# A change to a kernel

A Trainium2 kernel in Tile for eight cores. Each change is traced through the code before it is run; then its result is given, and at the end why.

## The inputs

From the reference program:

~~~python
D_MODEL = 1024
BATCH = 1
SEQ = 256
DEPTH = 2
N_MIXERS = 2
N_SUB = 3
EPS = 1e-6
HG_KDIM = 128
HG_HEADS = D_MODEL // HG_KDIM
HG_VDIM = D_MODEL // HG_HEADS
HG_F = HG_HEADS * HG_KDIM
HG_CHUNK = 64
GM_FFN = 6 * D_MODEL
GM_HALF = GM_FFN // 2
GM_GROUPS = 8
GM_GDIM = GM_HALF // GM_GROUPS
GM_CHUNK = 128
D_FF = ((8 * D_MODEL // 3 + 127) // 128) * 128
N_HGRN = (DEPTH + 1) // 2
N_GMLP = DEPTH // 2
kernel_name = "hybrid_hgrn2_gmlp_macaron_adaln"
_drawn_inputs = setup_float32
def setup_float32(seed: int = 0) -> dict:
    key = jax.random.key(0)
    ks = jax.random.split(key, 24)
    f32 = jnp.float32
    def nrm(k, shape, s):
        return s * jax.random.normal(k, shape, f32)
    return {
        "x": nrm(ks[0], (BATCH, SEQ, D_MODEL), 1.0),
        "c": nrm(ks[1], (BATCH, D_MODEL), 1.0),
        "ada_w": nrm(ks[2], (DEPTH, D_MODEL, 3 * N_SUB * D_MODEL), 0.5 * D_MODEL ** -0.5),
        "ada_b": nrm(ks[3], (DEPTH, 3 * N_SUB * D_MODEL), 0.02),
        "norm_pre": 1.0 + nrm(ks[4], (DEPTH, N_SUB, D_MODEL), 0.02),
        "norm_post": 1.0 + nrm(ks[5], (DEPTH, N_SUB, D_MODEL), 0.02),
        "ffn_w_in": nrm(ks[6], (DEPTH, 2, D_MODEL, 2 * D_FF), D_MODEL ** -0.5),
        "ffn_w_out": nrm(ks[7], (DEPTH, 2, D_FF, D_MODEL), D_FF ** -0.5),
        "hg_w_in": nrm(ks[8], (N_HGRN, D_MODEL, 2 * HG_F + 2 * D_MODEL), D_MODEL ** -0.5),
        "hg_w_out": nrm(ks[9], (N_HGRN, D_MODEL, D_MODEL), D_MODEL ** -0.5),
        "hg_out_norm": 1.0 + nrm(ks[10], (N_HGRN, HG_VDIM), 0.02),
        "hg_lb": nrm(ks[11], (DEPTH + 1, HG_F), 0.1),
        "gm_w_in": nrm(ks[12], (N_GMLP, D_MODEL, GM_FFN), D_MODEL ** -0.5),
        "gm_b_in": nrm(ks[13], (N_GMLP, GM_FFN), 0.02),
        "gm_ln_g": 1.0 + nrm(ks[14], (N_GMLP, GM_HALF), 0.02),
        "gm_ln_b": nrm(ks[15], (N_GMLP, GM_HALF), 0.02),
        "gm_w_s": nrm(ks[16], (N_GMLP, GM_GROUPS, GM_CHUNK, GM_CHUNK), GM_CHUNK ** -0.5),
        "gm_b_s": 1.0 + nrm(ks[17], (N_GMLP, GM_GROUPS, GM_CHUNK), 0.02),
        "gm_w_out": nrm(ks[18], (N_GMLP, GM_HALF, D_MODEL), GM_HALF ** -0.5),
    }
def setup_float32(seed=0):
    import zlib
    import numpy as np
    out = dict(_drawn_inputs(seed))
    spreads = {}
    factors = {'norm_pre': 4.254,
     'norm_post': 5.616,
     'hg_out_norm': 7.929,
     'hg_lb': 8.0,
     'gm_b_in': 8.0,
     'gm_ln_g': 8.0,
     'gm_ln_b': 8.0,
     'gm_b_s': 8.0}
    for name, (base, spread) in spreads.items():
        noise = np.random.default_rng([zlib.crc32(name.encode()), seed]).standard_normal(out[name].shape)
        drawn = base * np.exp(spread * noise) if base else spread * noise
        out[name] = __import__('jax').numpy.asarray(drawn.astype(out[name].dtype))
    for name, factor in factors.items():
        out[name] = (out[name] * factor).astype(out[name].dtype)
    return out
def setup_inputs():
    return {k: jnp.asarray(v).astype(jnp.bfloat16) for k, v in setup_float32(0).items()}
~~~

## The kernel

This version passes the check below. Parts that the changes do not touch are left out, as marked.

~~~python
import ml_dtypes
import numpy as np
import concourse.bass as bass
from concourse import mybir
BF = mybir.dt.bfloat16
F32 = mybir.dt.float32
I32 = mybir.dt.int32
ACTF = mybir.ActivationFunctionType
OP = mybir.AluOpType
AX = mybir.AxisListType
ALL = ("core_a", "core_b", "hbm")
EPS = 1e-6
RSQRT_MAGIC = float(0x5F3759DF)
NCH = 8
# ... lines 15 to 20 left out
def input_shard_spec():
    return {
# ... lines 23 to 26 left out
        "hg_lb": (None, ALL),
# ... lines 28 to 33 left out
def _tables():
# ... lines 35 to 37 left out
    G = np.zeros((n, 9, n), np.float32)
    M = np.zeros((n, 8, n), np.float32)
# ... lines 40 to 49 left out
    ident = np.eye(n, dtype=np.float32)
    tri = (s <= t).astype(np.float32)
    stat = (t // 8 == s // 8) / 1024.0
    tab = np.concatenate([ident, tri, stat, G.reshape(n, -1), M.reshape(n, -1)], axis=1)
    return tab.astype(ml_dtypes.bfloat16)
def kernel(tc, ins, outs):
    nc = tc.nc
    x, out = ins["x"], outs[0]
    pid = nc.sync.partition_id()
    tab_d = nc.inline_tensor(_tables(), name="tables")
    E = mybir.EngineType
    pe, act, dve, pool, sp = nc.tensor, nc.scalar, nc.vector, nc.gpsimd, nc.sync
    with (
# ... lines 63 to 66 left out
        tc.psum_pool(name="ps", bufs=1) as pp,
    ):
        a2a = [[xp.tile([128, 2, 8, 64], BF, name=f"a2a{s}{h}") for h in range(2)] for s in range(6)]
        agb = [[xp.tile([128, 8, NCH, 16], BF, name=f"ag{s}{h}") for h in range(2)] for s in range(6)]
        modb = [xp.tile([128, 8, 24], F32, name=f"mod{i}") for i in range(6)]
        ag0 = [xp.tile([128, 8, NCH, 16], BF, name=f"agx{h}") for h in range(2)]
        lnst = [xp.tile([128, 8, 3], F32, name=f"lnst{h}") for h in range(2)]
        shared = [t[:] for p in a2a for t in p] + [t[:] for p in agb for t in p]
        shared += [t[:] for t in modb + ag0 + lnst]
        with (
            tc.collective(replica_groups=[list(range(8))], shared_outs=shared, sems=48) as cc,
            tc.manual_schedule(engines={E.PE, E.Activation, E.DVE, E.Pool, E.SP}),
        ):
            sems = list(cc.sems)
            def send(dst, src, **pat):
                sem = sems.pop()
                inc = cc.remote_dma_broadcast_einops(dst, src, remote_sem=sem, **pat)
                cc.wait_inc(sem, inc, acquire=[dst])
            flow = []
            def bulk(dst, src):
                d = sp.dma_start(out=dst, in_=src)
                if len(flow) >= WINDOW and len(flow) > FREE:
                    tc.add_manual_dep(d.ins, flow[-WINDOW].ins.name, mybir.DependencyInfo(
                        mybir.DependencyClass.Sync, mybir.DependencyReason.DATA), reason="load window")
                flow.append(d)
            ada = {}
            def load_ada(i, eng=None):
                ada[i] = wp.tile([128, 3072], BF, name=f"ada{i}", tag="ada", bufs=3)
                src = ins["ada_w"][i // 3, :, (i % 3) * 3072:(i % 3 + 1) * 3072]
                if eng is not None:
                    eng.dma_start(out=ada[i][:], in_=src)
                else:
                    for k in range(4):
                        bulk(ada[i][:, k * 768:(k + 1) * 768], src[:, k * 768:(k + 1) * 768])
            load_ada(0, act)
# ... lines 102 to 118 stand in the diff
                l, j = i // 2, i % 2
                wi = wp.tile([128, NCH, 2, FF], BF, name=f"wi{i}", tag="wi", bufs=2)
                for k in range(NCH):
                    bulk(wi[:, k], ins["ffn_w_in"][l, j, k * 128:(k + 1) * 128, :]
                         .rearrange("p (a e) -> p a e", a=2)[:, :, bass.ds(pid * FF, FF)])
                w_in[i] = wi
                wo = wp.tile([128, 3, 1024], BF, name=f"wo{i}", tag="wo", bufs=2)
                for k in range(3):
                    for q in range(2):
                        bulk(wo[0:KT[k], k, q * 512:(q + 1) * 512], ins["ffn_w_out"][l, j, k * 128:k * 128 + KT[k], q * 512:(q + 1) * 512])
                w_out[i] = wo
            load_ffn(0)
            load_ada(1)
            sp.dma_start(out=adab[1][:], in_=ins["ada_b"][1].rearrange("(c d) -> c d", d=128))
            onm = cp.tile([128, 1], BF, name="onm")
            sp.dma_start(out=onm[:], in_=ins["hg_out_norm"][0].rearrange("(p o) -> p o", o=1))
            hwi = wp.tile([128, NCH, 4, 128], BF, name="hwi")
            for k in range(NCH):
                bulk(hwi[:, k], ins["hg_w_in"][0, k * 128:(k + 1) * 128, :]
                     .rearrange("p (f e) -> p f e", f=4)[:, :, bass.ds(pid * 128, 128)])
            for q in range(2):
                n = 17 * 64
                bulk(tab[:, 384 + q * n:384 + (q + 1) * n], tab_d[:, 384 + q * n:384 + (q + 1) * n])
            hwo = wp.tile([128, 1024], BF, name="hwo")
            bulk(hwo[:], ins["hg_w_out"][0])
# ... lines 144 to 148 left out
            gwi = wp.tile([128, NCH, 2, GC], BF, name="gwi")
            for k in range(NCH):
                bulk(gwi[:, k], ins["gm_w_in"][0, k * 128:(k + 1) * 128, :]
                     .rearrange("p (a e) -> p a e", a=2)[:, :, bass.ds(pid * GC, GC)])
            gbu = cp.tile([3, 128], BF, name="gbu")
            sp.dma_start(out=gbu[:], in_=ins["gm_b_in"][0, bass.ds(pid * GC, GC)].rearrange("(a b) -> a b", b=128))
            gbv = cp.tile([1, GC], BF, name="gbv")
            sp.dma_start(out=gbv[:], in_=ins["gm_b_in"][:, bass.ds(pid * GC + 8 * GC, GC)])
            glg = cp.tile([128, GC], BF, name="glg")
            sp.dma_start(out=glg[:], in_=ins["gm_ln_g"].broadcast_to([128, GC]))
            glb = cp.tile([1, GC], BF, name="glb")
            sp.dma_start(out=glb[:], in_=ins["gm_ln_b"][:, :])
            gws = cp.tile([128, 128], BF, name="gws")
            sp.dma_start(out=gws[:], in_=ins["gm_w_s"][0, 0])
            gbs = cp.tile([1, 128], BF, name="gbs")
            sp.dma_start(out=gbs[:], in_=ins["gm_b_s"][0])
            gwo = wp.tile([128, 3, 1024], BF, name="gwo")
            for k in range(3):
                for q in range(2):
                    bulk(gwo[:, k, q * 512:(q + 1) * 512], ins["gm_w_out"][0, k * 128:(k + 1) * 128, q * 512:(q + 1) * 512])
            load_ada(5)
            load_ffn(3)
            ident = tab[:, 0:128]
            tri = tab[:, 128:256]
            Gt = tab[:, 384:384 + 9 * 128]
            Mt = tab[:, 384 + 9 * 128:384 + 17 * 128].rearrange("p (l t) -> p l t", t=128)
# ... lines 175 to 179 left out
            dve.memset(epsc[:], EPS)
            nhalf = cp.tile([128, 1], F32, name="nhalf")
            dve.memset(nhalf[:], -0.5)
            def rsqrt(ms, name):
                v = wk.tile([128, 1], F32, name=name + "v")
                dve.tensor_scalar(v[:], ms, EPS, None, OP.add)
                y = wk.tile([128, 1], F32, name=name)
                pool.tensor_tensor(y[:], v[:], nhalf[:], OP.pow)
                return y[:]
            def act_tables(name):
                act.preload_act_table_set(name)
            SILU, LN_EXP, GELU = "silu_and_others", "natural_log_exp_and_others", "gelu_apprx_tanh_and_others"
            identf = cp.tile([128, 128], F32, name="identf")
            statf = cp.tile([128, 128], F32, name="statf")
            act_tables(LN_EXP)
            ce = cp.tile([128, 1], F32, name="ce")
            act.activation(ce[:], c_sb[:], ACTF.Exp, scale=-1.0)
            dve.tensor_scalar(ce[:], ce[:], 1.0, None, OP.add)
            dve.reciprocal(ce[:], ce[:])
            cond = cp.tile([128, 1], BF, name="cond")
# ... lines 200 to 211 stand in the diff
                pe.transpose(ps[:], src, tab[0:rows, 0:rows])
                sb = cp.tile([128, rows], F32, name=name)
                dve.tensor_copy(sb[:], ps[:])
# ... lines 215 to 231 stand in the diff
                ps = pp.tile([128, 2, 128], F32, name="ps_ac", tag="st")
# ... lines 233 to 240 stand in the diff
            ALLROWS = slice(0, 128)
            def row_sq(src, P, name):
                jk = wk.tile([128, 128], BF, name="c_sq")
                ss = wk.tile([128, 1], F32, name=name)
                act.activation(jk[P], src, ACTF.Square, accum_out=ss[P])
                return ss
            def tok_rsqrt(par, ss, P, col, name):
                ps = pp.tile([128, 1], F32, name="ps_st", tag="st")
                pe.matmul(ps[P], statf[P, P], ss[P], start=True, stop=True)
                v = wk.tile([128, 1], F32, name=name + "v")
                dve.tensor_scalar(v[P], ps[P], EPS, None, OP.add)
                y = wk.tile([128, 1], F32, name=name)
                pool.tensor_tensor(y[P], v[P], nhalf[P], OP.pow)
                return y[P]
            h_now = {}
            def publish(s, h, g, hb):
                if g is None:
                    buf = agb[s][h] if s >= 0 else ag0[h]
                    send(buf[:], hb, repeat="R p c t -> S p R c t")
                    for q in range(2):
# ... lines 261 to 271 left out
            adabT = [None, None]
            xres = [cp.tile([128, 128], F32, name=f"xres{h}") for h in range(2)]
            ada_mm(0)
            ss0 = [row_sq(xo[:, h, :], ALLROWS, "c_s0") for h in range(2)]
            prmT = rows_to_cols(prm[:], 96, "prmT")
            adabT[0] = rows_to_cols(adab[0][:], 72, "adabT0")
            r0 = [tok_rsqrt(h, ss0[h], ALLROWS, 0, "r0") for h in range(2)]
            xr, pt0 = [], []
            for h in range(2):
                xr.append(wk.tile([128, 128], BF, name="c_hs"))
                act.activation(xr[h][:], xo[:, h, :], ACTF.Copy, scale=r0[h])
                pt0.append(pp.tile([128, 128], F32, name="ps_pt", tag=f"y{h}"))
                pe.matmul(pt0[h][:], xr[h][:], ident, start=True, stop=True)
            hg_keep = {}
            lb_max = cp.tile([128, 128], F32, name="lb_mx")
            dve.tensor_tensor(lb_max[:], lbn[:, 0, :], lbn[:, 1, :], OP.max)
            dve.tensor_tensor(lb_max[:], lb_max[:], lbn[:, 2, :], OP.max)
            lb_e = cp.tile([128, 3, 128], F32, name="lb_e")
            dve.tensor_tensor(lb_e[:], lbn[:], lb_max[:].unsqueeze(1).broadcast_to([128, 3, 128]), OP.subtract)
            act.activation(lb_e[:], lb_e[:], ACTF.Exp)
            hg_keep["e"] = lb_e
            act_tables(SILU)
            mods_dve(0)
            for h in range(2):
                pt = pt0[h][:].rearrange("p (t c) -> p c t", t=16)
                ha = wk.tile([128, NCH, 16], F32, name="c_xa")
                dve.tensor_tensor(ha[:], pt, bc_ch(coefs[0][0][:, 0, :]), OP.mult)
                hb = wk.tile([128, NCH, 16], BF, name="c_hb")
                dve.tensor_tensor(hb[:], ha[:], bc_ch(coefs[0][1]), OP.add)
                publish(-1, h, None, hb[:])
            mods_bc(0)
            for h in range(2):
                dve.tensor_copy(xres[h][:], xo[:, h, :])
            def emit_out(s, h, lhs, rhs, parts):
                po = [pp.tile([128, 4, 128], F32, name="ps_o", tag=f"o{b}") for b in range(2)]
                src = wk.tile([128, 8, 16, NCH], BF, name="a2a_src")
                n = len(parts)
                def unit(kt):
                    for b in range(2):
                        for d in range(4):
                            pe.matmul(po[b][:, d, :], lhs(kt, b * 4 + d), rhs(kt), start=(kt == 0 and d == 0), stop=(kt == n - 1 and d == 3), skip_group_check=True)
                        if kt < n - 1:
                            continue
                        o_v = po[b][:].rearrange("p c (s t) -> p s t c", t=16)
                        s_v = src[:, :, :, b * 4:b * 4 + 4]
                        act.copy(s_v[:, 0:4], o_v[:, 0:4])
                        dve.tensor_copy(s_v[:, 4:8], o_v[:, 4:8])
                    if kt == n - 1:
                        dst = a2a[s][h][:].rearrange("p g r f -> p (g r f)").rearrange("p (r f) -> p r f", r=8)
                        send(dst, src[:].rearrange("p s t c -> p s (t c)"), rearrange="R p S f -> S p R f")
                return [lambda kt=kt: unit(kt) for kt in range(n)]
            def ffn_units(i, s, h, g):
                hv = h_now[h, g]
                hid = [wk.tile([128, 64], BF, name=f"hid{j}") for j in range(3)]
                pab = [None] * 3
                def w_unit(j, ab):
                    n = KT[j]
# ... lines 329 to 334 stand in the diff
                        return
                    e = wk.tile([128, 64], F32, name="f_e")
                    act.activation(e[0:n, :], p[0:n, 0, :], ACTF.Silu)
                    dve.tensor_tensor(hid[j][0:n, :], e[0:n, :], p[0:n, 1, :], OP.mult)
                st = {}
                def o_unit(kt):
                    if kt == 0:
                        st["po"] = pp.tile([128, NCH, 64], F32, name="ps_o", tag=f"o{g}")
                    po = st["po"]
                    n = KT[kt]
                    for ch in range(NCH):
                        pe.matmul(po[:, ch, :], w_out[i][0:n, kt, ch * 128:(ch + 1) * 128], hid[kt][0:n, :],
                                  start=(kt == 0 and ch == 0), stop=(kt == 2 and ch == NCH - 1), skip_group_check=True)
                    if kt < 2:
                        return
                    src = wk.tile([128, 8, 8, NCH], BF, name="a2a_src")
                    o_v = po[:].rearrange("p c (s t) -> p s t c", t=8)
                    act.copy(src[:, 0:4], o_v[:, 0:4])
                    dve.tensor_copy(src[:, 4:8], o_v[:, 4:8])
                    send(a2a[s][h][:, g], src[:].rearrange("p s t c -> p s (t c)"), rearrange="R p S f -> S p R f")
                units = [lambda j=j, ab=ab: w_unit(j, ab) for j in range(3) for ab in range(2)]
                return units + [lambda kt=kt: o_unit(kt) for kt in range(3)]
            def hg_setup_b():
                e = hg_keep["e"]
                sm = cp.tile([128, 128], F32, name="lb_s")
                dve.tensor_tensor(sm[:], e[:, 0, :], e[:, 1, :], OP.add)
                dve.tensor_tensor(sm[:], sm[:], e[:, 2, :], OP.add)
                dve.reciprocal(sm[:], sm[:])
                lb = cp.tile([128, 128], F32, name="lb_n")
                dve.tensor_tensor(lb[:], e[:, 0, :], sm[:], OP.mult)
                oml = cp.tile([128, 128], F32, name="oml_n")
                dve.tensor_scalar(oml[:], lb[:], -1.0, 1.0, OP.mult, OP.add)
# ... lines 367 to 370 left out
                hg_keep["hl"] = (lb, lbh, lbl)
            def hg_setup_c():
                lb, lbh, lbl = hg_keep["hl"]
                ps = pp.tile([128, 128], F32, name="ps_lb", tag="st")
                pe.matmul(ps[:, 0:1], lbh[:], ident[:, 0:1], start=True, stop=False)
                pe.matmul(ps[:, 0:1], lbl[:], ident[:, 0:1], start=False, stop=True)
                omt = cp.tile([128, 1], F32, name="omt")
                dve.tensor_copy(omt[:], ps[:, 0:1])
                onf = cp.tile([128, 1], F32, name="onf")
                dve.tensor_copy(onf[:], onm[:])
                hg_keep["c"] = (lb, omt, onf)
                adabT[1] = rows_to_cols(adab[1][:], 72, "adabT1")
            def hg_units(s, h):
                hv = lambda k: t["hc"][:, k, :]
                lb, omt, onf = hg_keep["c"]
                t = {}
                def u_hc(g):
                    if g == 0:
                        t["hc"] = wk.tile([128, NCH, 128], BF, name="h_contig")
# ... lines 390 to 395 stand in the diff
                    act.activation(e[:], pfi[:, 0, :], ACTF.Exp, scale=-1.0)
                    dve.tensor_scalar(e[:], e[:], BIG, None, OP.min)
                    r = wk.tile([128, 128], F32, name="hg_r", tag="b7")
                    dve.tensor_tensor(r[:], e[:], lb[:], OP.mult)
                    ln1 = wk.tile([128, 128], F32, name="hg_ln1", tag="f_e")
                    act.activation(ln1[:], e[:], ACTF.Ln, bias=1.0)
                    act.activation(r[:], r[:], ACTF.Ln, bias=1.0)
                    ln = wk.tile([128, 128], F32, name="hg_ln")
                    dve.tensor_tensor(ln[:], r[:], ln1[:], OP.subtract)
                    hi = wk.tile([128, 128], BF, name="hg_hi")
                    dve.tensor_copy(hi[:], ln[:])
                    lo = wk.tile([128, 128], BF, name="hg_lo")
                    dve.tensor_tensor(lo[:], ln[:], hi[:], OP.subtract)
                    v = cp.tile([128, 128], BF, name=f"hg_v{h}")
                    act.copy(v[:], pfi[:, 1, :])
                    t.update(hi=hi, lo=lo, v=v)
                def u_tr(j):
                    if j == 0:
                        t["pq"] = pp.tile([128, 3, 128], F32, name="ps_qfg", tag="ab1")
                        t["e3"] = wk.tile([128, 3, 128], F32, name="hg_e3", tag="b3")
                    pq, e = t["pq"], t["e3"]
                    col = (0, 3, 1)[j]
                    for k in range(NCH):
                        pe.matmul(pq[:, j, :], hwi[:, k, col, :], hv(k), start=(k == 0), stop=(k == NCH - 1))
                    act.activation(e[:, j, :], pq[:, j, :], ACTF.Exp, scale=1.0 if j == 2 else -1.0)
                    if j < 2:
                        return
                    dve.tensor_scalar(e[:], e[:], BIG, None, OP.min)
                    r = wk.tile([128, 3, 128], F32, name="hg_r3", tag="b5")
                    act.activation(r[:], e[:], ACTF.Ln, bias=1.0)
                    act.activation(r[:], r[:], ACTF.Exp, scale=-1.0)
# ... lines 427 to 432 stand in the diff
                            if b == 0:
                                pe.matmul(pa[0][:], w[:], Gt[:, 0:512], start=(q == 0), stop=(q == 1))
                            else:
                                pe.matmul(pa[1][:, 0:3, :], w[:], Gt[:, 512:896], start=(q == 0), stop=False, skip_group_check=True)
                                pe.matmul(pa[1][:, 3, :], w[:], Gt[:, (7 + h) * 128:(8 + h) * 128], start=False, stop=(q == 1), skip_group_check=True)
                        act.activation(Ex[:, b * 4:b * 4 + 4, :], pa[b][:], ACTF.Exp)
                    t["E"] = Ex
                def u_qkg():
                    r, pq = t["r3"], t["pq"]
                    kT = wk.tile([128, 128], BF, name="hg_kT")
                    dve.tensor_scalar(kT[:], r[:, 2, :], omt[:, 0:1], None, OP.mult)
                    qT = wk.tile([128, 128], BF, name="hg_qT")
                    dve.tensor_tensor(qT[:], r[:, 0, :], pq[:, 0, :], OP.mult)
                    gT = wk.tile([128, 128], F32, name="hg_gT")
                    dve.scalar_tensor_tensor(gT[:], pq[:, 1, :], onf[:], r[:, 1, :], OP.mult, OP.mult)
                    t.update(kT=kT, qT=qT, gT=gT)
                def u_sc():
                    Ex = t["E"]
                    qx = wk.tile([128, 8, 128], BF, name="hg_qx", tag="b1")
                    kx = wk.tile([128, 8, 128], BF, name="hg_kx", tag="b4")
                    for b in range(2):
                        sl = slice(b * 4, b * 4 + 4)
                        dve.tensor_tensor(kx[:, sl, :], Ex[:, sl, :], t["kT"][:].unsqueeze(1).broadcast_to([128, 4, 128]), OP.mult)
                        dve.tensor_tensor(qx[:, sl, :], Ex[:, sl, :], t["qT"][:].unsqueeze(1).broadcast_to([128, 4, 128]), OP.mult)
                    t.update(qx=qx, kx=kx)
# ... lines 458 to 463 stand in the diff
                        for j in range(4):
                            l = b * 4 + j
                            if l < 7:
                                pe.matmul(psc[b][:, j, :], kx[:, l, :], qx[:, l, :], start=True, stop=True)
                            else:
                                pe.matmul(psc[b][:, j, :], t["kT"][:], t["qT"][:], start=True, stop=True)
                        dve.tensor_tensor(P[:, b * 4:b * 4 + 4, :], psc[b][:], Mt[:, b * 4:b * 4 + 4, :], OP.mult)
                    if h == 1:
                        pcx = pp.tile([128, 128], F32, name="ps_cx", tag="ab2")
                        pe.matmul(pcx[:], hg_keep["kx"][:, 7, :], qx[:, 7, :], start=True, stop=True)
                        Px = wk.tile([128, 128], BF, name="hg_Px")
                        act.copy(Px[:], pcx[:])
                        t["Px"] = Px
                    t["P"] = P
# ... lines 478 to 483 stand in the diff
                        pe.matmul(po[:], t["v"][:], P[:, l, :], start=(l == 0 and h == 0), stop=(l == 7))
                    osq = wk.tile([128, 128], BF, name="hg_osq")
                    act.activation(osq[:], po[:], ACTF.Square)
                    og = wk.tile([128, 128], F32, name="hg_og", tag="b7")
                    dve.tensor_tensor(og[:], t["gT"][:], po[:], OP.mult)
                    t.update(osq=osq, og=og)
                def u_hn():
                    osq, og = t["osq"], t["og"]
                    pst = pp.tile([128, 128], F32, name="ps_hst", tag="ab2")
                    pe.matmul(pst[:], onesV[:], osq[:], start=True, stop=True)
                    lr = wk.tile([128, 128], F32, name="hg_lr", tag="b6")
                    act.activation(lr[:], pst[:], ACTF.Ln, bias=epsc[:])
                    act.activation(lr[:], lr[:], ACTF.Exp, scale=-0.5)
                    oh = wk.tile([128, 128], BF, name="hg_oh")
                    dve.tensor_tensor(oh[:], og[:], lr[:], OP.mult)
                    t["oh"] = oh
                u = dict(hc0=lambda: u_hc(0), hc1=lambda: u_hc(1), nat=u_nat, q=lambda: u_tr(0), g=lambda: u_tr(1), f=lambda: u_tr(2), arg=u_arg, qkg=u_qkg,
                         sc=u_sc, ho=u_ho, hn=u_hn)
                (u["out"],) = emit_out(
# ... lines 503 to 505 left out
            def gm_setup(i):
                if i == 0:
                    gm["bu"] = rows_to_cols(gbu[:], 3, "gm_bu")
                    ps = pp.tile([128, 128], BF, name="ps_wsT", tag="st")
                    pe.transpose(ps[:], gws[:], ident)
                    wsT = cp.tile([128, 128], BF, name="wsT")
                    dve.tensor_tensor(wsT[:], tri, ps[:], OP.mult)
                    gm["wsT"] = wsT
                    return
                ps2 = pp.tile([1, 128], F32, name="ps_wsum", tag="st")
                pe.matmul(ps2[:], ones1[:, 0:1], gm["wsT"][:], start=True, stop=True)
                wsr = cp.tile([1, 128], F32, name="wsr")
                dve.tensor_copy(wsr[:], ps2[:])
                wsh = cp.tile([1, 128], BF, name="wsh")
                dve.tensor_copy(wsh[:], wsr[:])
                wsl = cp.tile([1, 128], BF, name="wsl")
                dve.tensor_tensor(wsl[:], wsr[:], wsh[:], OP.subtract)
                gm["rows"] = (wsh, wsl)
            def gm_units(s, h):
                hv = lambda k: t["hc"][:, k, :]
                t = {}
                def u_hc(g):
                    if g == 0:
                        t["hc"] = wk.tile([128, NCH, 128], BF, name="h_contig")
# ... lines 530 to 535 stand in the diff
                    vg = wk.tile([128, GC], BF, name="gm_vg", tag="b0")
                    act.activation(vg[:], pv[:], ACTF.Gelu_apprx_tanh)
                    st = wk.tile([128, 6], F32, name="gm_bn")
                    dve.bn_stats(st[:], vg[:])
                    mv = wk.tile([128, 2], F32, name="gm_mv")
                    dve.bn_aggr(mv[:], st[:])
                    tp = wk.tile([128, 3], F32, name="gm_tp")
                    dve.memset(tp[:, 0:1], float(GC))
                    dve.tensor_copy(tp[:, 1:2], mv[:, 0:1])
                    dve.tensor_scalar(tp[:, 2:3], mv[:, 1:2], float(GC), None, OP.mult)
                    send(lnst[h][:], tp[:], repeat="R p f -> S p R f")
                    t["vg"] = vg
                def u_u(j):
                    if j == 0:
                        t["pu"] = pp.tile([128, 3, 128], F32, name="ps_u", tag="ab1")
                        t["uT"] = wk.tile([128, 3, 128], BF, name="gm_uT", tag="b3")
                    pu, uT = t["pu"], t["uT"]
                    for k in range(NCH):
                        pe.matmul(pu[:, j, :], gwi[:, k, 0, j * 128:(j + 1) * 128], hv(k), start=(k == 0), stop=(k == NCH - 1))
                    act.activation(uT[:, j, :], pu[:, j, :], ACTF.Gelu_apprx_tanh, bias=gm["bu"][:, j:j + 1])
# ... lines 556 to 563 left out
                def u_ln():
# ... lines 565 to 568 left out
                    dve.scalar_tensor_tensor(vh[:], t["vg"][:], mv[:, 0:1], glg[:], OP.subtract, OP.mult)
                    wr = wk.tile([128, 128], BF, name="gm_wr")
                    dve.tensor_scalar(wr[:], gm["wsT"][:], rs, None, OP.mult)
                    t.update(vh=vh, wr=wr)
                def u_sp():
                    hid = wk.tile([128, 3, 128], BF, name="gm_hid", tag="b6")
                    for j in range(3):
                        pe.matmul(t["psp"][:, j, :], t["vh"][:, j * 128:(j + 1) * 128], t["wr"][:], start=False, stop=True, skip_group_check=True)
                        dve.tensor_tensor(hid[:, j, :], t["uT"][:, j, :], t["psp"][:, j, :], OP.mult)
                    t["hid"] = hid
                u = dict(hc0=lambda: u_hc(0), hc1=lambda: u_hc(1), v=u_v, u0=lambda: u_u(0), u1=lambda: u_u(1), u2=lambda: u_u(2), b=u_b, ln=u_ln, sp=u_sp)
                o = emit_out(s, h, lambda kt, ch: gwo[:, kt, ch * 128:(ch + 1) * 128], lambda kt: t["hid"][:, kt, :], (128,) * 3)
                u.update(o0=o[0], o1=o[1], o2=o[2])
                return u
            xb = [cp.tile([128, 128], BF, name=f"xb{h}") for h in range(2)]
            def chain_segs(s, h, g, par):
                t = {}
                CT = coefs[s][2]
                P = ALLROWS if g is None else slice(g * 64, g * 64 + 64)
                m = P.stop - P.start
                T = m // 8
                def seg0():
                    if g is None:
                        part = a2a[s][h][:].rearrange("p g r f -> p (g r f)").rearrange("p (r f) -> p r f", r=8)
# ... lines 593 to 598 stand in the diff
                    yc = wk.tile([128, 128], F32, name="c_yc")
# ... lines 600 to 683 stand in the diff
~~~

## The check

Each version is built for the chip and then run in the instruction-level simulator with its race detector on. The run must end, and the outputs must be finite and agree with the reference within bounds. A version can fail by a data race, a semaphore race, a deadlock, NaN or inf, wrong values, a read of memory that it has not written, or a refusal by the build. The simulator fills memory that was never written with NaN and refuses most reads of bytes that still belong to an earlier tile. Tile gives a tile its slot at its first write; tiles of one tag take their slots in the order in which the code first writes them, while other ready work may be reordered; a deadlock over slots is found when the kernel is built. The race detector takes semaphore waits and drains, with what follows from them, as order. Queue order serves between TensorE's matmuls and transposes, except in the row-tile case below; on another engine it does not order a compute instruction's write after an earlier compute instruction's read, whatever the distance. It also counts as data races, when nothing orders them, two engines on one PSUM bank and 32-partition quadrant, reads included; two matmuls from different row tiles of one tiling mode into one bank and quadrant; and two Pool instructions in which different Q7 cores both read or both write the same 16 partitions, the cores being counted from each operand's start partition. A wait on an engine's compute instruction covers its earlier compute instructions. Most reads of SBUF or PSUM bytes last written under another tensor's name are refused, padding included.

## Change 1, to the kernel above

~~~diff
--- before.py
+++ after.py
@@ -102,17 +102,17 @@
             c_sb = cp.tile([128, 1], BF, name="c_sb")
             sp.dma_start(out=c_sb[:], in_=ins["c"][0].rearrange("(p o) -> p o", o=1))
             tab = cp.tile([128, 384 + 17 * 128], BF, name="tab")
-            act.dma_start(out=tab[:, 0:384], in_=tab_d[:, 0:384])
+            sp.dma_start(out=tab[:, 0:384], in_=tab_d[:, 0:384])
             xo = cp.tile([128, 2, 128], BF, name="xo")
             for h in range(2):
                 sp.dma_start(out=xo[:, h, :], in_=x[0, bass.ds(pid * 16 + h * 128, 16), :].rearrange("t (c d) -> (t c) d", d=128))
             prm = cp.tile([96, 128], BF, name="prm")
-            act.dma_start(out=prm[0:48, :], in_=ins["norm_pre"].rearrange("l s (c d) -> (l s c) d", d=128))
-            act.dma_start(out=prm[48:96, :], in_=ins["norm_post"].rearrange("l s (c d) -> (l s c) d", d=128))
+            sp.dma_start(out=prm[0:48, :], in_=ins["norm_pre"].rearrange("l s (c d) -> (l s c) d", d=128))
+            sp.dma_start(out=prm[48:96, :], in_=ins["norm_post"].rearrange("l s (c d) -> (l s c) d", d=128))
             adab = [cp.tile([72, 128], BF, name=f"adab{l}") for l in range(2)]
-            act.dma_start(out=adab[0][:], in_=ins["ada_b"][0].rearrange("(c d) -> c d", d=128))
+            sp.dma_start(out=adab[0][:], in_=ins["ada_b"][0].rearrange("(c d) -> c d", d=128))
             lbn = cp.tile([128, 3, 128], BF, name="lbn")
-            act.dma_start(out=lbn[:], in_=ins["hg_lb"].rearrange("(o a) b -> o a b", o=1).broadcast_to([128, 3, 128]))
+            sp.dma_start(out=lbn[:], in_=ins["hg_lb"].rearrange("(o a) b -> o a b", o=1).broadcast_to([128, 3, 128]))
             w_in = {}
             w_out = {}
             def load_ffn(i):
@@ -200,12 +200,15 @@
             dve.tensor_tensor(cond[:], ce[:], c_sb[:], OP.mult)
             dve.tensor_copy(statf[:], tab[:, 256:384])
             dve.tensor_copy(identf[:], ident)
+            def warm(dst, n):
+                for _ in range(n):
+                    pe.matmul(dst, ident, ident, start=True, stop=True)
             def ada_mm(i):
                 ps = pp.tile([128, 24], F32, name="ps_ada", tag="st")
                 for j in range(24):
                     pe.matmul(ps[:, j:j + 1], ada[i][:, j * 128:(j + 1) * 128], cond[:], start=True, stop=True)
                 sb = wk.tile([128, 24], F32, name="ada_sb")
-                dve.tensor_copy(sb[:], ps[:])
+                act.copy(sb[:], ps[:])
                 send(modb[i][:], sb[:], repeat="R p f -> S p R f")
             def rows_to_cols(src, rows, name):
                 ps = pp.tile([128, rows], BF, name="ps_rt", tag="st")
@@ -215,17 +218,19 @@
                 return sb
             coefs = {}
             def mods_dve(i):
+                eng = dve if i == 0 else pool
+                red = wk.tile([128, 24], F32, name="mods_r")
+                dve.tensor_reduce(red[:], modb[i][:].rearrange("p r j -> p j r"), AX.X, OP.add)
                 m = cp.tile([128, 24], F32, name=f"mods{i}")
-                dve.tensor_reduce(m[:], modb[i][:].rearrange("p r j -> p j r"), AX.X, OP.add)
-                dve.tensor_tensor(m[:], m[:], adabT[i // 3][:, (i % 3) * 24:(i % 3 + 1) * 24], OP.add)
+                eng.tensor_tensor(m[:], red[:], adabT[i // 3][:, (i % 3) * 24:(i % 3 + 1) * 24], OP.add)
                 ac = wk.tile([128, 2, NCH], F32, name="ac")
-                dve.scalar_tensor_tensor(ac[:, 0, :], m[:, 8:16], 1.0, prmT[:, i * 8:i * 8 + 8], OP.add, OP.mult)
-                dve.scalar_tensor_tensor(ac[:, 1, :], m[:, 16:24], 1.0 if i % 3 == 1 else 0.5, prmT[:, 48 + i * 8:56 + i * 8], OP.mult, OP.mult)
+                eng.scalar_tensor_tensor(ac[:, 0, :], m[:, 8:16], 1.0, prmT[:, i * 8:i * 8 + 8], OP.add, OP.mult)
+                eng.scalar_tensor_tensor(ac[:, 1, :], m[:, 16:24], 1.0 if i % 3 == 1 else 0.5, prmT[:, 48 + i * 8:56 + i * 8], OP.mult, OP.mult)
                 coefs[i] = [ac, m[:, 0:8]]
             def mods_bc(i):
                 ac = coefs[i][0]
                 acb = wk.tile([128, 2, 16, NCH], F32, name="acb", tag="acb", bufs=1)
-                dve.tensor_copy(acb[:], ac[:].unsqueeze(2).broadcast_to([128, 2, 16, NCH]))
+                pool.tensor_copy(acb[:], ac[:].unsqueeze(2).broadcast_to([128, 2, 16, NCH]))
                 coefs[i].append(acb)
             def mods_pe(i):
                 acb = coefs[i][2]
@@ -233,8 +238,7 @@
                 for j in range(2):
                     pe.matmul(ps[:, j, :], acb[:, j].rearrange("p t c -> p (t c)"), identf[:], start=True, stop=True)
                 tb = wk.tile([128, 2, 128], F32, name="act")
-                dve.tensor_copy(tb[:, 0, :], ps[:, 0, :])
-                act.copy(tb[:, 1, :], ps[:, 1, :])
+                act.copy(tb[:], ps[:])
                 coefs[i] = (tb[:, 0, :], coefs[i][1], tb[:, 1, :])
             def bc_ch(ap):
                 return ap.unsqueeze(2).broadcast_to([128, NCH, 16])
@@ -329,6 +333,8 @@
                     if ab == 0:
                         pab[j] = pp.tile([128, 2, 64], F32, name="ps_ab", tag=f"ab{j}")
                     p = pab[j]
+                    if j == 0 and ab == 0:
+                        warm(p[:].rearrange("p a t -> p (a t)"), 30 if s == 0 and (h, g) == (0, 0) else 4)
                     for k in range(NCH):
                         pe.matmul(p[0:n, ab, :], w_in[i][:, k, ab, j * 128:j * 128 + n], hv(k), start=(k == 0), stop=(k == NCH - 1))
                     if ab == 0:
@@ -390,6 +396,7 @@
                     contig(s - 1, h, t["hc"], g)
                 def u_nat():
                     pfi = pp.tile([128, 2, 128], F32, name="ps_fi", tag="ab0")
+                    warm(pfi[:, 0, :], 8)
                     for k in range(NCH):
                         pe.matmul(pfi[:], t["hc"][:, k, :], hwi[:, k, 1:3, :], start=(k == 0), stop=(k == NCH - 1))
                     e = wk.tile([128, 128], F32, name="hg_e", tag="b6")
@@ -427,6 +434,7 @@
                     t["r3"] = r
                 def u_arg():
                     pa = [pp.tile([128, 4, 128], F32, name="ps_arg", tag=f"o{b}") for b in range(2)]
+                    warm(pa[0][:, 0, :], 6)
                     Ex = wk.tile([128, 8, 128], BF, name="hg_E", tag="b0")
                     for b in range(2):
                         for q, w in enumerate((t["hi"], t["lo"])):
@@ -458,6 +466,7 @@
                     if h == 0:
                         hg_keep["kx"], hg_keep["v"] = kx, t["v"]
                     psc = [pp.tile([128, 4, 128], F32, name="ps_sc", tag=f"o{b}") for b in range(2)]
+                    warm(psc[0][:, 0, :], 10)
                     P = wk.tile([128, 8, 128], BF, name="hg_P", tag="b2")
                     kx, qx = t["kx"], t["qx"]
                     for b in range(2):
@@ -478,6 +487,7 @@
                 def u_ho():
                     P = t["P"]
                     po = pp.tile([128, 128], F32, name="ps_ho", tag="ab2")
+                    warm(po[:], 8)
                     if h == 1:
                         pe.matmul(po[:], hg_keep["v"][:], t["Px"][:], start=True, stop=False)
                     for l in range(8):
@@ -530,6 +540,7 @@
                     contig(s - 1, h, t["hc"], g)
                 def u_v():
                     pv = pp.tile([128, GC], F32, name="ps_v", tag="ab0")
+                    warm(pv[:, 0:128], 10)
                     for k in range(NCH):
                         pe.matmul(pv[:], t["hc"][:, k, :], gwi[:, k, 1, :], start=(k == 0), stop=False)
                     pe.matmul(pv[:], ones1[0:1, :], gbv[:], start=False, stop=True)
@@ -593,6 +604,7 @@
                     else:
                         part = a2a[s][h][:, g]
                     py = pp.tile([128, 128], F32, name="ps_y", tag=f"y{par}")
+                    warm(py[:], 2)
                     for r in range(8):
                         pe.matmul(py[P], part[:, r, :], ident, start=(r == 0), stop=(r == 7))
                     t["ss"] = row_sq(py[P], P, "c_s1")
@@ -600,84 +612,81 @@
                     dve.tensor_tensor(yc[P], CT[P], py[P], OP.mult)
                     t["yc"] = yc
                 def seg1():
-                    r = tok_rsqrt(par, t["ss"], P, 0, "rp")
+                    t["r"] = tok_rsqrt(par, t["ss"], P, 0, "rp")
+                def seg2():
                     if s == 5:
-                        dve.scalar_tensor_tensor(xb[h][P], t["yc"][P], r, xres[h][P], OP.mult, OP.add)
+                        dve.scalar_tensor_tensor(xb[h][P], t["yc"][P], t["r"], xres[h][P], OP.mult, OP.add)
                         if g != 0:
                             send(agb[s][h][:].rearrange("p r c t -> p r (c t)"), xb[h][:], repeat="R p f -> S p R f")
                         return
-                    dve.scalar_tensor_tensor(xres[h][P], t["yc"][P], r, xres[h][P], OP.mult, OP.add)
+                    dve.scalar_tensor_tensor(xres[h][P], t["yc"][P], t["r"], xres[h][P], OP.mult, OP.add)
                     t["ss"] = row_sq(xres[h][P], P, "c_s2")
                     xa = wk.tile([128, 128], F32, name="c_xa")
-                    dve.tensor_tensor(xa[P], xres[h][P], coefs[s + 1][0][P], OP.mult)
+                    pool.tensor_tensor(xa[P], xres[h][P], coefs[s + 1][0][P], OP.mult)
                     t["xa"] = xa
-                def seg2():
-                    r = tok_rsqrt(par, t["ss"], P, 1, "rq")
+                def seg3():
+                    t["r"] = tok_rsqrt(par, t["ss"], P, 1, "rq")
+                def seg4():
                     hs = wk.tile([128, 128], BF, name="c_hs")
-                    act.activation(hs[P], t["xa"][P], ACTF.Copy, scale=r)
+                    act.activation(hs[P], t["xa"][P], ACTF.Copy, scale=t["r"])
                     t["hs"] = hs
-                def seg3():
+                def seg5():
                     pt = pp.tile([128, m], F32, name="ps_pt", tag=f"y{par}")
                     pe.matmul(pt[:], t["hs"][P], ident[P, P], start=True, stop=True)
                     hb = wk.tile([128, NCH, T], BF, name="c_hb")
                     dve.tensor_tensor(hb[:], pt[:].rearrange("p (t c) -> p c t", t=T),
                                       coefs[s + 1][1].unsqueeze(2).broadcast_to([128, NCH, T]), OP.add)
                     publish(s, h, g, hb[:])
-                return [seg0, seg1, seg2, seg3] if s < 5 else [seg0, seg1]
+                return [seg0, seg1, seg2, seg3, seg4, seg5] if s < 5 else [seg0, seg1, seg2]
             def final(h):
                 src = agb[5][h][:].rearrange("p r c t -> p r (c t)")
                 dst = out[0, h * 128:(h + 1) * 128, :].rearrange("(r t) (c d) -> (t c) r d", t=16, d=128)
                 sp.dma_start(out=dst, in_=src)
             GROUPS = [(0, 0), (0, 1), (1, 0), (1, 1)]
-            def ffn(i, s, extra):
-                chains = {}
+            WHEN = ((1, 5), (2, 0), (2, 3), (2, 5), (2, 8), (3, 1))
+            def ffn(i, s, events):
+                events = list(events)
                 for j, (h, g) in enumerate(GROUPS):
-                    work = list(extra.get(j, ()))
-                    if j >= 1:
-                        work += [(4, chains[j - 1][0]), (8, chains[j - 1][1])]
-                    if j >= 2 and s < 5:
-                        work += [(5, chains[j - 2][2]), (8, chains[j - 2][3])]
                     for n, u in enumerate(ffn_units(i, s, h, g)):
                         u()
-                        for m, f in work:
-                            if m == n:
+                        for b, m, f in events:
+                            if (b, m) == (j, n):
                                 f()
-                    chains[j] = chain_segs(s, h, g, j % 2)
-                return chains
-            def mods_hooks(s):
-                return {0: [(3, lambda: ada_mm(s))], 1: [(1, lambda: mods_dve(s)), (1, lambda: mods_bc(s)), (6, lambda: mods_pe(s))]}
+                    for (b, m), f in zip(WHEN, chain_segs(s, h, g, j % 2)):
+                        events.append((j + b, m, f))
+                    events.sort(key=lambda e: e[:2])
+                return [(b - 4, m, f) for b, m, f in events if b >= 4]
+            def mods_events(s):
+                return [(0, 3, lambda: ada_mm(s)), (1, 4, lambda: mods_dve(s)), (1, 4, lambda: mods_bc(s)), (2, 1, lambda: mods_pe(s))]
             def go(*fs):
                 for f in fs:
                     f()
-            c = ffn(0, 0, {0: [(3, lambda: mods_pe(0)), (6, hg_setup_b), (7, hg_setup_c)],
-                           1: [(5, lambda: ada_mm(1)), (8, lambda: mods_dve(1)), (8, lambda: mods_bc(1)), (8, lambda: mods_pe(1))]})
+            ev = ffn(0, 0, [(0, 3, lambda: mods_pe(0)), (0, 8, hg_setup_b), (1, 2, hg_setup_c), (1, 4, lambda: ada_mm(1)),
+                            (2, 0, lambda: mods_dve(1)), (2, 0, lambda: mods_bc(1)), (2, 3, lambda: mods_pe(1))])
             act_tables(LN_EXP)
             u = hg_units(1, 0)
             w = hg_units(1, 1)
-            go(u["hc0"], c[2][2], u["hc1"], u["nat"], c[3][0], u["q"], c[2][3], u["g"], c[3][1], u["f"], u["arg"], c[3][2], u["qkg"], c[3][3], u["sc"],
+            B2, F1, C2, A3, D2, E2, B3, F2, C3, D3, E3, F3 = [f for _, _, f in ev]
+            go(B2, F1, u["hc0"], C2, D2, A3, u["hc1"], u["nat"], E2, B3, u["q"], F2, u["g"], C3, u["f"], D3, u["arg"], E3, u["qkg"], F3, u["sc"],
                w["hc0"], u["ho"], u["hn"], w["hc1"], w["nat"], w["q"], w["g"], u["out"], w["f"], lambda: ada_mm(2), w["arg"], w["qkg"],
                lambda: mods_dve(2), lambda: mods_bc(2))
             c = chain_segs(1, 0, None, 0)
-            go(c[0], w["sc"], lambda: mods_pe(2), c[1], w["ho"], c[2], w["hn"], c[3], w["out"], lambda: act_tables(SILU))
+            go(c[0], w["sc"], lambda: mods_pe(2), c[1], c[2], w["ho"], c[3], w["hn"], c[4], c[5], w["out"], lambda: act_tables(SILU))
             d = chain_segs(1, 1, None, 1)
-            e = mods_hooks(3)
-            e[0] += [(4, d[0]), (8, d[1])]
-            e[1] += [(5, d[2]), (6, d[3])]
-            c = ffn(1, 2, e)
-            e = mods_hooks(4)
-            e[0] += [(4, c[3][0]), (8, c[3][1]), (5, c[2][2]), (8, c[2][3])]
-            e[1] += [(5, c[3][2]), (8, c[3][3])]
-            e[2] = [(2, lambda: gm_setup(0))]
-            e[3] = [(2, lambda: gm_setup(1))]
-            c = ffn(2, 3, e)
+            ev = [(0, 4, d[0]), (0, 7, d[1]), (1, 1, d[2]), (1, 3, d[3]), (1, 6, d[4]), (1, 8, d[5])]
+            ev = ffn(1, 2, ev + mods_events(3))
+            ev = ffn(2, 3, ev + mods_events(4) + [(2, 4, lambda: gm_setup(0)), (3, 2, lambda: gm_setup(1))])
             act_tables(GELU)
             u = gm_units(4, 0)
             w = gm_units(4, 1)
-            go(u["hc0"], c[2][2], u["hc1"], u["v"], c[2][3], c[3][0], u["u0"], c[3][1], u["u1"], u["u2"], u["b"], c[3][2], u["ln"], c[3][3],
+            B2, F1, C2, A3, D2, E2, B3, F2, C3, D3, E3, F3 = [f for _, _, f in ev]
+            go(B2, F1, u["hc0"], C2, D2, A3, u["hc1"], u["v"], E2, B3, u["u0"], F2, C3, u["u1"], D3, u["u2"], E3, u["b"], F3, u["ln"],
                u["sp"], u["o0"], lambda: ada_mm(5), u["o1"], u["o2"], lambda: mods_dve(5), lambda: mods_bc(5), w["hc0"], w["hc1"], w["v"])
             c = chain_segs(4, 0, None, 0)
-            go(c[0], lambda: mods_pe(5), w["u0"], c[1], w["u1"], w["u2"], w["b"], c[2], w["ln"], c[3], w["sp"],
+            go(c[0], lambda: mods_pe(5), w["u0"], c[1], w["u1"], c[2], w["u2"], c[3], w["b"], c[4], c[5], w["ln"], w["sp"],
                w["o0"], w["o1"], w["o2"], lambda: act_tables(SILU))
             d = chain_segs(4, 1, None, 1)
-            c = ffn(3, 5, {0: [(4, d[0]), (8, d[1])], 1: [(5, d[2]), (6, d[3])], 3: [(8, lambda: final(0))]})
-            go(c[3][0], c[3][1], lambda: final(1))
+            ev = [(0, 4, d[0]), (0, 7, d[1]), (1, 1, d[2]), (1, 3, d[3]), (1, 6, d[4]), (1, 8, d[5])]
+            ev = ffn(3, 5, ev)
+            B2, C2, A3, B3, C3 = [f for _, _, f in ev]
+            go(B2, C2, A3, lambda: final(0), B3, C3, lambda: final(1))
~~~

### Trace

1. Hunks in diff order.
- Loads: five `act.dma_start` calls (`tab`, `prm` twice, `adab[0]`, `lbn`) become `sp.dma_start`.
- `warm(dst, n)` is new; it issues `ident` matmuls into a PSUM slice. The `ada_mm` copy moves from DVE to ACT.
- `mods_dve`: new wk tile `red`. For i > 0 the add and both `scalar_tensor_tensor` go to Pool.
- `mods_bc`: the `acb` copy goes to Pool. `mods_pe`: one ACT copy instead of a DVE and an ACT copy.
- `warm` is called on tags `ab0`, `o0`, `ab2` and `y{par}`.
- `chain_segs`: four segments become six, and `xa` goes to Pool.
- `ffn`: hooks become events keyed (block, unit), with `WHEN` and carry-over; the `go` lists are rewritten.

2. Loads. Same destinations, only another HWDGE queue. Readers wait on the DMA that wrote the tile. Nothing depends on the ACT queue, so this closes.

3. Does `warm` spoil an accumulation? `pe.matmul(dst, ident, ident, start=True, stop=True)` clears the bank's bits and overwrites. In `w_unit` the next matmul has `start=(k == 0)`, so the leftover is overwritten. `u_nat`, `u_v` and seg0 start the same way.
- `u_arg`: `pa[0]` starts with `start=(q == 0)`.
- `u_ho`: with h = 1 the `Px` matmul has `start=True`; with h = 0, l = 0 starts.
- seg0: `warm(py[:], 2)` covers 128 partitions and `py[P]` covers 64 where `g` is 0 or 1. All of them have K = 128, hence one row tile, and TensorE writes land in issue order.
- `w_unit` with j = 0 has n = 128, so the whole tile is valid. Closed.

4. Are the new ACT and Pool operands in legal memory? `act.copy(sb[:], ps[:])` and `act.copy(tb[:], ps[:])` read PSUM, which ScalarE may do. The Pool operands `red`, `adabT`, `prmT`, `m`, `ac`, `acb`, `xres`, `tb` and `xa` are SBUF tiles. Pool never sees PSUM. The Trainium skill does not say whether Pool takes `scalar_tensor_tensor`; its general elementwise use leaves a small doubt.

5. Are the segments ordered right against coefficients and slots? `WHEN` gives chain j seg0 at (j+1,5), seg1 (j+2,0), seg2 (j+2,3), seg3 (j+2,5), seg4 (j+2,8) and seg5 (j+3,1).
- In `ffn(0, 0)`, `mods_pe(1)` at (2,3) and chain 0's seg2 at (2,3) share a key. The sort is stable and `mods_pe(1)` was listed first, so `coefs[1][0]` is the `tb` slice by then.
- Tag `y{par}`: `pt` of chain j at (j+3,1) precedes `py` of chain j+2 at (j+3,5).
- `c_yc` is written at (j+1,5) and last read at (j+2,3), before the next write at (j+2,5). `c_xa`, `c_hs` and the statistics have one live tile each as well.
- `act` has two live tiles at most: coefs s and s+1. No slot cycle appears.

6. Carry-over unpacking. With s < 5, events with b ≥ 4 are chain 1's seg5 (4,1), chain 2's seg1 to seg5, and chain 3's six: 12 names. Sorted: C1's seg5 (4,1) appears as an extra candidate, so the count is 1 + 5 + 6. Chain 2's seg0 is at (3,5) and its seg1 at (4,0). The order is B2 (4,0), F1 (4,1), C2 (4,3), then D2 and A3, both at (4,5).

7. Correction to step 6: D2 was appended before A3, so the stable sort gives B2, F1, C2, D2, A3, E2, B3, F2, C3, D3, E3, F3. At s = 5: chain 2's B and C, then chain 3's A, B, C: five names. Closed.

8. Pool order. Which Pool instructions put different Q7 cores on one 16-partition group? Cores count from the operand's start partition. A full-height instruction serves partitions 64–127 by cores 4–7; one on P = 64:128 serves them by cores 0–3. The Trainium skill's GPSIMD page says consecutive Pool instructions are no barrier between the cores. Every meeting of a full-height instruction and a P = 64:128 one therefore needs a wait chain.

9. First meeting, `ffn(0, 0)`. `mods_bc(1)` at (2,0) is full height. Chain 1 (g = 1) has its `pow` at (3,0). Between them `mods_pe(1)` at (2,3) makes PE wait on the Pool copy. PE's later stat matmul feeds DVE's `v`, and Pool's `pow` waits on `v`. Ordered.

10. Into HGRN: `mods_dve(2)` comes after F3. F3's DVE add waits on PE, which waited on ACT's `hs`, which waited on the Pool `rq`; a wait covers earlier Pool work, `xa` included. DVE's `red` follows, and Pool waits on `red`. Ordered.

11. `ffn(1, 2)`: `d` is full height, and `mods_dve(3)` at (1,4) is too. The first P = 64:128 Pool instruction is at (3,0), after `mods_pe(3)` at (2,1). Ordered.

12. `ffn(2, 3)`: the carried events of s = 2 include chain 3, h = 1, g = 1, P = 64:128. B is at (1,0), C (1,3), D (1,5) and E (1,8). `mods_events(4)` places `mods_dve(4)` and `mods_bc(4)` at (1,4). Pool's order is then:
- (1,0) `pow` on 64:128.
- (1,3) `pool.tensor_tensor(xa[P], xres[h][P], coefs[s + 1][0][P], OP.mult)`, cores 0–3 on 64–127.
- (1,4) `eng.tensor_tensor(m[:], red[:], ...)`, two `scalar_tensor_tensor`, and the `acb` copy, cores 4–7 on 64–127.
- (1,5) `pow` on 64:128, cores 0–3.

13. Does anything order `xa` before the add into `m`? The add waits on DVE's `red`. DVE issued the `xres` update, which `xa` itself waits for, and then `red`, which reads `modb[4]`. `red` does not read `xa`; `xa` is first read by ACT in seg4 at (1,8). The two instructions share no tile, so no data dependency makes a wait between them. Unless a wait orders them, cores 4–7 may start the add while cores 0–3 still work on `xa`: both write, and both read, the groups 64–127.

14. Does anything order the `acb` copy before the `pow` at (1,5)? The `pow` waits on `v`, from DVE, from the PE stat matmul, from ACT's `row_sq`. PE waits on `acb` only in `mods_pe(4)` at (2,1). None of the chain has waited on the copy, so no data dependency orders this pair either.

15. Weighing. PSUM flags, slots and coefficient order hold. The likely fault is at (1,3)/(1,4)/(1,5) of `ffn(2, 3)`: half-height Pool work on partitions 64–127 beside full-height `mods` work moved to Pool, with no data dependency either side. It follows from the fixed program order, so every schedule has it. Second is the small doubt about `scalar_tensor_tensor` on Pool at build. The forecast is a data race between Pool cores.

Verdict before the run: it fails with a data race (chance of passing: 10 in 100).

### Result

The version was refused by the build.

~~~text
ValueError: I-730: Engine Pool is invalid for TensorScalarPtr instruction. Must be DVE. A scalar_tensor_tensor runs only on the Vector engine (DVE), and the compiler refuses the program. Use nc.vector.scalar_tensor_tensor
~~~

## Trying a fix

I-730 says that engine Pool is invalid for a TensorScalarPtr instruction and that `scalar_tensor_tensor` runs only on DVE. For i > 0, `eng = dve if i == 0 else pool` sends both `eng.scalar_tensor_tensor` lines of `mods_dve` to Pool; the first such call is `mods_dve(1)`. Step 4 held this as a doubt. The two lines must go back to DVE, while the add and the `acb` copy stay on Pool. The refusal also hides the race of steps 12 to 14: in `ffn(2, 3)` the full-height add and copy at (1,4) stand between half-height `xa` and `pow`. They can have a place after the carried F3 at (2,1), with `mods_pe` before the `pow` at (3,0). Chain 0 reads `coefs[4]` at (2,3), so `mods_pe` may share that key, listed first.

~~~diff
--- before.py
+++ after.py
@@ -225,6 +225,6 @@
                 eng.tensor_tensor(m[:], red[:], adabT[i // 3][:, (i % 3) * 24:(i % 3 + 1) * 24], OP.add)
                 ac = wk.tile([128, 2, NCH], F32, name="ac")
-                eng.scalar_tensor_tensor(ac[:, 0, :], m[:, 8:16], 1.0, prmT[:, i * 8:i * 8 + 8], OP.add, OP.mult)
-                eng.scalar_tensor_tensor(ac[:, 1, :], m[:, 16:24], 1.0 if i % 3 == 1 else 0.5, prmT[:, 48 + i * 8:56 + i * 8], OP.mult, OP.mult)
+                dve.scalar_tensor_tensor(ac[:, 0, :], m[:, 8:16], 1.0, prmT[:, i * 8:i * 8 + 8], OP.add, OP.mult)
+                dve.scalar_tensor_tensor(ac[:, 1, :], m[:, 16:24], 1.0 if i % 3 == 1 else 0.5, prmT[:, 48 + i * 8:56 + i * 8], OP.mult, OP.mult)
                 coefs[i] = [ac, m[:, 0:8]]
             def mods_bc(i):
@@ -658,5 +658,5 @@
                 return [(b - 4, m, f) for b, m, f in events if b >= 4]
             def mods_events(s):
-                return [(0, 3, lambda: ada_mm(s)), (1, 4, lambda: mods_dve(s)), (1, 4, lambda: mods_bc(s)), (2, 1, lambda: mods_pe(s))]
+                return [(0, 3, lambda: ada_mm(s)), (2, 1, lambda: mods_dve(s)), (2, 1, lambda: mods_bc(s)), (2, 3, lambda: mods_pe(s))]
             def go(*fs):
                 for f in fs:
~~~

No `scalar_tensor_tensor` is left on Pool. At (2,1) F3 comes first by the stable sort; its DVE add follows PE, ACT and the last half-height `pow`, and Pool's add waits on the later `red`. After the copy, `mods_pe` leads PE's stat matmul, `v` and the `pow` at (3,0). What remains is Pool work in left-out lines such as `contig` or `u_ln`, or a slot count in `wk`. These weigh less than the closed chains. Chance of passing: 77 in 100.

The patched version passed the check.

The pass confirms that with both `scalar_tensor_tensor` lines on DVE the build accepts the version, so the patch cures the fault for the check; it was not run on a chip. It gives up Pool for those two lines and places the `mods` work of `mods_events` later. "The refusal also hides the race" is unproven: the message names no race, and no run kept the events at (1,4) with the two lines back on DVE.

## Why change 1 failed

The rule that decides is the one the message states: the opcode belongs to the Vector engine alone. It concerns the pair of engine and instruction, so operands in legal memory do not help. Before the change both coefficient lines of `mods_dve` were written `dve.`, as are the other printed calls of that kind, and no engine variable stood between. The refusal says nothing about the order of Pool's work.

On a chip. The build refuses this version, so no program exists and nothing reaches a chip.

The trace in hindsight. Step 4 went wrong. It reached the right question, whether Pool takes `scalar_tensor_tensor`, settled the memory of the operands, and then let the opcode pass as "a small doubt". Step 15 ranked it second, though a build refusal comes before any simulated race.

The printed code gave a hint: every printed `scalar_tensor_tensor` before the change was on `dve`, while the kernel that passed used Pool for `tensor_tensor`. That hint alone does not prove the limit.

Step 15 called a race between Pool cores certain: "every schedule has it". No run reported one. The refused version never reached the detector, and the patched version had the events moved. The printed lines do not carry such certainty either: the trace found no data dependency in them, but step 13 itself left open that a wait orders the two. The race should have stayed a suspicion, and the try took it over as a fact.

Steps 6 and 7 hold: step 6 counted the 12 carried events rightly, and step 7, though headed a correction, only settled the tie of D2 and A3 at (4,5).

To carry over. When a change routes instructions through an engine variable, check each opcode for every engine the variable can hold. A `scalar_tensor_tensor` sent to Pool is refused by the build.
